# A change to a kernel

A Trainium2 kernel in Tile. Each change is traced through the code before it is run; then its result is given, and at the end why.

## The inputs

From the reference program:

~~~python
D_MODEL = 1024
BATCH = 1
SEQ = 2048
DEPTH = 1
DEC_BATCH = 1
DEC_SEQ = 64
PAST_LEN = 4096
CHUNK = 64
QBLK = 128
SB_HEADS = 8
SB_HEAD_DIM = 128
SB_WIDTH = SB_HEADS * SB_HEAD_DIM
POOL_WINDOWS = (2, 4, 8, 16)
POOL_GROUPS = len(POOL_WINDOWS)
POOL_WIDTH = D_MODEL
POOL_GROUP_DIM = POOL_WIDTH // POOL_GROUPS
POOL_BUF = max(POOL_WINDOWS) - 1
IN_COLS = 4 * SB_WIDTH + 2 * POOL_WIDTH + 2 * D_MODEL
EPS = 1e-6
kernel_name = "stickbreak_pool_gated_hybrid_step"
_drawn_inputs = setup_inputs
def setup_inputs(seed: int = 0) -> dict:
    key = jax.random.key(seed)
    ks = jax.random.split(key, 13)
    f = jnp.float32
    nrm = lambda k, s, sc: jax.random.normal(k, s, f) * sc
    return {
        "x_prompt": nrm(ks[0], (BATCH, SEQ, D_MODEL), 1.0),
        "x_sample": nrm(ks[1], (DEC_BATCH, DEC_SEQ, D_MODEL), 1.0),
        "cache_k": nrm(ks[2], (DEPTH, DEC_BATCH, PAST_LEN, SB_HEADS, SB_HEAD_DIM), 1.0),
        "cache_v": nrm(ks[3], (DEPTH, DEC_BATCH, PAST_LEN, SB_HEADS, SB_HEAD_DIM), 1.0),
        "state_pool": nrm(ks[4], (DEPTH, DEC_BATCH, POOL_BUF, POOL_WIDTH), 1.0),
        "norm_g": 1.0 + nrm(ks[5], (DEPTH, D_MODEL), 0.05),
        "w_in": nrm(ks[6], (DEPTH, D_MODEL, IN_COLS), D_MODEL ** -0.5),
        "w_pool": nrm(ks[7], (DEPTH, POOL_GROUPS, POOL_GROUP_DIM, POOL_GROUP_DIM), POOL_GROUP_DIM ** -0.5),
        "pool_scale": 1.0 + nrm(ks[8], (DEPTH, POOL_WIDTH), 0.1),
        "w_br_a": nrm(ks[9], (DEPTH, SB_WIDTH, D_MODEL), SB_WIDTH ** -0.5),
        "w_br_b": nrm(ks[10], (DEPTH, POOL_WIDTH, D_MODEL), POOL_WIDTH ** -0.5),
        "w_out": nrm(ks[11], (DEPTH, D_MODEL, D_MODEL), D_MODEL ** -0.5),
        "final_g": 1.0 + nrm(ks[12], (D_MODEL,), 0.05),
    }
def setup_inputs(seed=0):
    import zlib
    import numpy as np
    out = dict(_drawn_inputs(seed))
    spreads = {}
    factors = {'cache_k': 5.235}
    for name, (base, spread) in spreads.items():
        noise = np.random.default_rng([zlib.crc32(name.encode()), seed]).standard_normal(out[name].shape)
        drawn = base * np.exp(spread * noise) if base else spread * noise
        out[name] = __import__('jax').numpy.asarray(drawn.astype(out[name].dtype))
    for name, factor in factors.items():
        out[name] = (out[name] * factor).astype(out[name].dtype)
    return out
~~~

## The kernel

This version passes the check below. Parts that the changes do not touch are left out, as marked.

~~~python
from contextlib import ExitStack
import concourse.bass as bass
import concourse.tile as tile
from concourse import bass_utils, mybir
from concourse.masks import make_identity
from concourse._compat import with_exitstack
F32 = mybir.dt.float32
F32R = mybir.dt.float32r
AF = mybir.ActivationFunctionType
ALU = mybir.AluOpType
PSUM = bass.MemoryType.PSUM
DRAM = bass.MemoryType.DRAM
P = 128
D = 1024
KT = D // P
H = 8
DH = 128
SEQ = 2048
DEC = 64
PAST = 4096
RA = SEQ // 2 + DEC
RB = SEQ // 2
R = SEQ + DEC
WINDOWS = (2, 4, 8, 16)
BUF = 15
EPS = 1e-6
SCALE = DH ** -0.5
NEG = -1e30
OFF_Q, OFF_K, OFF_V, OFF_GA, OFF_U, OFF_GB, OFF_M = (i * 1024 for i in range(7))
GROUPS_A = ((0, 512), (512, 256), (768, 320))
GROUPS_B = ((0, 512), (512, 512))
FINE_A = ((0, 256), (256, 256), (512, 256), (768, 320))
FINE_B = ((0, 256), (256, 256), (512, 256), (768, 256))
NR = 352
WFORMS = ("b11", "b21", "t2", "t1", "t3", "b22", "t4")
# ... lines 36 to 42 left out
):
# ... lines 44 to 50 left out
    dram = ctx.enter_context(tc.tile_pool(name="dram", bufs=1, space=DRAM))
    aT_d = dram.tile([D, R], F32, name="aT_d")
    bT_d = dram.tile([D, R], F32, name="bT_d")
    gb_d = dram.tile([D, R], F32, name="gb_d")
    sm_d = dram.tile([2 * D, R], F32, name="sm_d")
    mp_d = dram.tile([D, R], F32, name="mp_d")
    m_d = dram.tile([D, R], F32, name="m_d")
    tw_d = dram.tile([3, 4, D // 2, D // 2], F32, name="tw_d")
    const = ctx.enter_context(tc.tile_pool(name="const", bufs=1))
    ident = const.tile([P, P], F32, name="ident")
    make_identity(nc, ident)
    identr = const.tile([P, P], F32R, name="identr")
    rstd = const.tile([P, 17], F32, name="rstd")
    def split(hi, lo, src, eng=None):
        if eng == "v":
            nc.vector.tensor_copy(hi, src)
        else:
            nc.scalar.copy(hi, src)
        (nc.gpsimd if eng == "g" else nc.vector).tensor_tensor(lo, src, hi.bitcast(F32), op=ALU.subtract)
    def rsqrt_of_mean(out, ss, tmp):
        v = tmp[0]
        nc.vector.tensor_scalar(v, ss, 1.0 / D, EPS, op0=ALU.mult, op1=ALU.add)
        nc.scalar.activation(tmp[1], v, AF.Sqrt)
        nc.vector.reciprocal(out, tmp[1])
        nc.vector.tensor_tensor(tmp[1], out, out, op=ALU.mult)
        nc.vector.tensor_tensor(tmp[1], tmp[1], v, op=ALU.mult)
        nc.vector.tensor_scalar(tmp[1], tmp[1], -0.5, 1.5, op0=ALU.mult, op1=ALU.add)
        nc.vector.tensor_tensor(out, out, tmp[1], op=ALU.mult)
    def row_tile(half, i):
        if half == 0 and i == 8:
            return xs, DEC
        r0 = half * 1024 + i * P
        return xp[r0:r0 + P], P
    clock = [0.0]
    waiting = []
    def mm_ns(n):
        return max(107.0, n * 0.4167)
    def defer(delay, fn):
        waiting.append((clock[0] + delay, fn))
    def settle(final=False):
        for w in [w for w in waiting if final or w[0] <= clock[0]]:
            waiting.remove(w)
            clock[0] += w[1]() or 0.0
    def run(*gens):
        gens = [[g, t, 0.0] for g, t in gens if g is not None]
        while gens:
            g = min(gens, key=lambda x: x[2] / x[1])
            try:
                ns = next(g[0])
                g[2] += ns
                clock[0] += ns
            except StopIteration:
                gens.remove(g)
            settle()
    def chain(*gs):
        for g in gs:
            yield from g
    def take(gen, ns):
        t = 0.0
        while t < ns:
            try:
                d = next(gen)
            except StopIteration:
                return
            t += d
            yield d
    with ExitStack() as front:
        pool = front.enter_context(tc.tile_pool(name="front", bufs=1, side="left"))
        psum = front.enter_context(tc.tile_pool(name="fpsum", bufs=2, space=PSUM))
        sidex = ExitStack()
        side = sidex.enter_context(tc.tile_pool(name="side", bufs=1, side="right"))
        attx = ExitStack()
        attp = attx.enter_context(tc.tile_pool(name="attp", bufs=1, side="right"))
        def stage(name):
            return side.tile([P, 528], F32, name=name, tag="st", bufs=4)
        def outgoing(name):
            return pool.tile([P, 512], F32, name=name, tag="out", bufs=3)
        mask2 = side.tile([P, DEC], F32R, name="mask2")
        ident2 = side.tile([P, DEC], F32, name="ident2")
        pscale = side.tile([P, KT], F32, name="pscale")
        icnt = side.tile([P, 16], F32, name="icnt")
        hist = side.tile([P, KT, BUF], F32, name="hist")
        shist = side.tile([P, KT, BUF], F32, name="shist")
        ss = pool.tile([P, 17], F32, name="ss")
        sq = [pool.tile([P, 17], F32, name=f"sq{i}") for i in range(2)]
        nc.vector.memset(ss, 1.0)
        nc.scalar.activation(sq[0], ss, AF.Sqrt)
        hhi = pool.tile([P, KT, RA], F32R, name="hhi")
        hlo = pool.tile([P, KT, RA], F32R, name="hlo")
        def square_sum(c, b, m, xt):
            jk = attp.tile([P, 528], F32, name="jk", tag="be", bufs=8)
            acc = pool.tile([P, 1], F32, name="acc", tag="acc", bufs=4)
            nc.scalar.activation(jk[0:m, 0:512], xt[0:m, 0:512], AF.Square,
                                 accum_out=ss[0:m, c:c + 1] if b == 0 else acc[0:m])
            if b == 1:
                nc.vector.tensor_tensor(ss[0:m, c:c + 1], ss[0:m, c:c + 1], acc[0:m], op=ALU.add)
        def root(c0, n):
            rsqrt_of_mean(rstd[:, c0:c0 + n], ss[:, c0:c0 + n], [t[:, c0:c0 + n] for t in sq])
        def load_x(half, i, b, t):
            src, m = row_tile(half, i)
            nc.sync.dma_start(t[0:m, 0:512], src[:, b * 512:(b + 1) * 512])
            return m
        def norm_gain():
            g = []
            for b in range(2):
                g.append(attp.tile([P, 528], F32, name="g_bc", tag="be", bufs=8))
                nc.sync.dma_start(g[b][:, 0:512], norm_g[0:1, b * 512:(b + 1) * 512].broadcast_to([P, 512]))
            return g
        def normalise(half, i, b, m, xt, gain):
            c = half * 9 + i
            x = xt[0:m, 0:512]
            if b and c > 1:
                nc.vector.tensor_scalar(x, x, rstd[0:m, c:c + 1], None, op0=ALU.mult)
                nc.gpsimd.tensor_tensor(x, x, gain[b][0:m, 0:512], op=ALU.mult)
            else:
                nc.vector.scalar_tensor_tensor(x, x, rstd[0:m, c:c + 1], gain[b][0:m, 0:512],
                                               op0=ALU.mult, op1=ALU.mult)
        def transposed_h(i, b, m, xt):
            tr = psum.tile([P, 512], F32, name="tr")
            trv = tr.rearrange("p (j r) -> p j r", j=4)
            for j in range(4):
                nc.tensor.transpose(trv[:, j, 0:m], xt[0:m, j * P:(j + 1) * P], ident[0:m, 0:m])
            split(hhi[:, b * 4:b * 4 + 4, i * P:i * P + m], hlo[:, b * 4:b * 4 + 4, i * P:i * P + m],
                  trv[:, :, 0:m])
            return 436.0
        x0 = {}
        gain0 = []
        def prepare_x0(i0, i1):
            for i in range(i0, i1):
                m = DEC if i == 8 else P
                if 4 <= i < 8:
                    both = attp.tile([P, 2, 512], F32, name="xt2", tag="v", bufs=4)
                for b in range(2):
                    if i < 4:
                        xt = attp.tile([P, 512], F32, name="xt", tag=("khi", "klo")[b], bufs=4)
# ... lines 186 to 198 left out
        def build_h0(i0, i1):
            for i in range(i0, i1):
                for b in range(2):
                    yield transposed_h(i, b, DEC if i == 8 else P, x0[i, b])
        def stats1():
            for i in range(8):
                for b in range(2):
                    xt = stage("xs")
                    load_x(1, i, b, xt)
                    square_sum(9 + i, b, P, xt)
                yield 1.0
            root(9, 8)
        def build_h1(i0, i1):
            gain = norm_gain()
            for i in range(i0, i1):
                for b in range(2):
                    xt = attp.tile([P, 528], F32, name="xb", tag="be", bufs=8)
                    load_x(1, i, b, xt)
                    normalise(1, i, b, P, xt, gain)
                    yield transposed_h(i, b, P, xt)
        def load_w(src, kts, width, eng=None):
            whi = pool.tile([P, kts, width], F32R, name="whi", tag="whi", bufs=2)
            wlo = pool.tile([P, kts, width], F32R, name="wlo", tag="wlo", bufs=2)
            sv = src.rearrange("(k p) c -> p k c", p=P)
            step = 512 // width
            for k in range(0, kts, step):
                raw = pool.tile([P, step, width], F32, name="raw", tag="raw", bufs=3)
                nc.sync.dma_start(raw, sv[:, k:k + step, :])
                split(whi[:, k:k + step], wlo[:, k:k + step], raw, eng)
            return whi, wlo
        def proj(groups, slabs, eng=None):
            ws = [load_w(win[:, col:col + P], KT, P, eng) for col, _ in slabs]
            for g, (c0, n) in enumerate(groups):
                for (whi, wlo), (_, evac) in zip(ws, slabs):
                    ps = psum.tile([P, 512], F32, name="pj")
# ... lines 234 to 241 left out
        def groups_of(half):
            return GROUPS_A if half == 0 else GROUPS_B
        def slab_ns(half):
            return 24 * sum(mm_ns(n) for _, n in groups_of(half))
        def gate_evac(half, dst, row, silu):
            def evac(g, c0, n, ps):
                s = outgoing("sgm")
                nc.scalar.activation(s[:, 0:n], ps[:, 0:n], AF.Sigmoid)
                if silu:
                    nc.vector.tensor_tensor(s[:, 0:n], ps[:, 0:n], s[:, 0:n], op=ALU.mult)
                r0 = half * RA + c0
                nc.sync.dma_start(dst[row:row + P, r0:r0 + n], s[:, 0:n])
            return evac
        def merge_gate(half, c):
            return (OFF_M + c * P, gate_evac(half, sm_d, c * P, False))
        def branch_gate(half, c):
            return (OFF_GB + c * P, gate_evac(half, gb_d, c * P, True))
        def pool_group(half, gi):
# ... lines 260 to 262 left out
            wraw = pool.tile([P, 2, 256], F32, name="wraw", tag="raw", bufs=3)
            nc.sync.dma_start(wraw, w_pool[0, gi].rearrange("(k p) c -> p k c", p=P))
            wphi = side.tile([P, 2, 256], F32R, name="wphi")
            wplo = side.tile([P, 2, 256], F32R, name="wplo")
            split(wphi, wplo, wraw)
            def pooled(hi, lo, t0, n, ext, start):
                cur, width = ext, 1
                while width < w:
                    nxt = side.tile([P, 528], F32, name=f"s{2 * width}")
                    c0 = BUF - w + 2 * width
                    nc.vector.tensor_tensor(nxt[:, c0:BUF + n], cur[:, c0:BUF + n],
                                            cur[:, c0 - width:BUF + n - width], op=ALU.add)
                    cur, width = nxt, width * 2
                b0 = w if start else 0
                if start:
                    nc.vector.tensor_tensor(cur[:, BUF:BUF + w], cur[:, BUF:BUF + w], icnt[:, 0:w], op=ALU.mult)
                    nc.vector.tensor_tensor(cur[:, BUF:BUF + w], cur[:, BUF:BUF + w], ext[:, BUF:BUF + w],
                                            op=ALU.subtract)
                res = cur[:, BUF + b0:BUF + n]
                nc.vector.scalar_tensor_tensor(res, res, 1.0 / w, ext[:, BUF + b0:BUF + n],
                                               op0=ALU.mult, op1=ALU.subtract)
                split(hi[:, t0:t0 + n], lo[:, t0:t0 + n], cur[:, BUF:BUF + n])
            def evac_u(s):
                c = gi * 2 + s
                def evac(g, c0, n, ps):
                    hi = side.tile([P, 512], F32R, name="phi", tag="qhi", bufs=3)
                    lo = side.tile([P, 512], F32R, name="plo", tag="qlo", bufs=3)
                    parts[s, g] = (hi, lo)
                    ext = stage("ext")
                    last = g == len(groups) - 1
                    npr = min(n, 1024 - c0)
                    if g == 0 and half == 0:
                        nc.gpsimd.memset(ext[:, 0:BUF], 0.0)
                    else:
                        nc.vector.tensor_copy(ext[:, 0:BUF], hist[:, c, :])
                    nc.scalar.copy(ext[:, BUF:BUF + npr], ps[:, 0:npr])
                    nc.vector.tensor_copy(hist[:, c, :], ext[:, npr:npr + BUF])
                    if half == 1 and last:
                        defer(2500, lambda: tail_out(c, hist[:, c, :], pool_prompt))
                    if npr < n:
# ... lines 303 to 307 left out
                        pooled(hi, lo, npr, DEC, es, False)
                    pooled(hi, lo, 0, npr, ext, half == 0 and g == 0)
                    if s == 1:
                        for t in range(2):
                            row, r0 = (gi * 2 + t) * P, half * RA + c0
                            gates[t, g] = attp.tile([P, 528], F32, name="gbl", tag="be", bufs=8)
# ... lines 314 to 317 left out
            def mapped(g, c0, n, s):
                r0 = half * RA + c0
                c = gi * 2 + s
                pb = psum.tile([P, 512], F32, name="z")
# ... lines 322 to 333 left out
        def tail_out(c, src, dst):
            tr = psum.tile([P, 512], F32, name="tr")
            nc.tensor.transpose(tr[0:BUF, 0:P], src, ident)
            t = side.tile([P, P], F32, name="tl", tag="sgs", bufs=2)
            nc.scalar.copy(t[0:BUF], tr[0:BUF, 0:P])
            nc.sync.dma_start(dst[0, 0, :, c * P:(c + 1) * P], t[0:BUF])
            return 107.0
        def constants():
            nc.vector.tensor_copy(identr, ident)
            mtmp = side.tile([P, P], F32, name="mtmp", tag="sgs", bufs=2)
            nc.gpsimd.memset(mtmp, 0.0)
            nc.gpsimd.affine_select(out=mtmp, in_=mtmp, compare_op=ALU.is_gt, fill=NEG, base=0,
                                    pattern=[[-1, P]], channel_multiplier=1)
            for src, dst in ((mtmp, mask2), (ident, ident2)):
                nc.vector.tensor_copy(dst[0:DEC], src[0:DEC, 0:DEC])
                nc.vector.tensor_copy(dst[DEC:P], src[DEC:P, DEC:P])
            for i in range(16):
                nc.gpsimd.memset(icnt[:, i:i + 1], 1.0 / (i + 1))
        def load_state():
# ... lines 353 to 357 left out
            def turned():
                tr = psum.tile([P, 512], F32, name="tr")
                for c in range(KT):
                    nc.tensor.transpose(tr[:, c * 16:c * 16 + BUF], sts[c // 4][0:BUF, c % 4 * P:(c % 4 + 1) * P],
                                        ident[0:BUF, 0:BUF])
                nc.vector.tensor_copy(shist, tr[:, 0:P].rearrange("p (c b) -> p c b", c=KT)[:, :, 0:BUF])
# ... lines 364 to 367 left out
        sq_d = [dram.tile([P, DEC], F32, name=f"sq_d{i}") for i in range(H)]
        sg_d = [dram.tile([P, DEC], F32, name=f"sg_d{i}") for i in range(H)]
        sk_d = [dram.tile([P, DEC], F32, name=f"sk_d{i}") for i in range(H)]
        sv_d = [dram.tile([DEC, P], F32, name=f"sv_d{i}") for i in range(H)]
        def kchunk():
            return (attp.tile([P, 512], F32R, name="khi", tag="khi", bufs=4),
                    attp.tile([P, 512], F32R, name="klo", tag="klo", bufs=4))
        def vchunk():
            t = attp.tile([P, 2, 512], F32R, name="v", tag="v", bufs=4)
            return t[:, 0], t[:, 1]
        def natural(src, rows, dst):
            tr = psum.tile([P, 512], F32, name="tr")
            nt = (rows + P - 1) // P
            m = min(rows, P)
            for j in range(nt):
                nc.tensor.transpose(tr[0:m, j * P:(j + 1) * P], src[:, j * m:(j + 1) * m], ident)
            nat = outgoing("nat")
            nc.scalar.copy(nat[0:m, 0:nt * P], tr[0:m, 0:nt * P])
            for t in dst:
                nc.sync.dma_start(t.rearrange("(j p) d -> p j d", p=m),
                                    nat[0:m, 0:nt * P].rearrange("p (j d) -> p j d", d=P))
            return nat
        def head_proj(half, hd, fine=False):
# ... lines 391 to 394 left out
            def staged(g, c0, n, ps):
                st = stage("kst")
                nc.scalar.copy(st[:, 0:n], ps[:, 0:n])
                return st, min(n, 1024 - c0), c0 // 512, c0 % 512
            def spill(kind, c, o, src):
                if half == 0:
                    if o == 0:
                        kvd[kind, hd, c] = dram.tile([P, 512], F32, name=f"{kind}d{hd}_{c}")
                    n = src.shape[-1]
                    nc.sync.dma_start(kvd[kind, hd, c][:, o:o + n], src)
# ... lines 405 to 413 left out
                def rows():
                    r0 = half * 1024 + c0
                    natural(st[:, 0:npr], npr, [kp[r0:r0 + npr, hd, :]])
                    if npr < n:
                        natural(st[:, npr:n], DEC, [ksm[:, hd, :]])
                    return n * 0.85
# ... lines 420 to 425 left out
                def rows():
                    r0 = half * 1024 + c0
                    nat = natural(st[:, 0:npr], npr, [vp[r0:r0 + npr, hd, :]])
                    split(vhi[:, o:o + npr], vlo[:, o:o + npr], nat[:, 0:npr], "v")
                    spill("v", c, o, nat[:, 0:npr])
                    if npr < n:
                        natural(st[:, npr:n], DEC, [vsm[:, hd, :], sv_d[hd]])
                    return n * 0.85
                defer(6500 if fine else 2500, rows)
            def evac_q(g, c0, n, ps):
                npr = min(n, 1024 - c0)
                blk, b0 = c0h + c0 // 512, c0 % 512
                if b0 == 0:
                    out["q"][blk] = (side.tile([P, 512], F32R, name="qhi", tag="qhi", bufs=3),
                                     side.tile([P, 512], F32R, name="qlo", tag="qlo", bufs=3))
                qhi, qlo = out["q"][blk]
                split(qhi[:, b0:b0 + npr], qlo[:, b0:b0 + npr], ps[:, 0:npr])
                if npr < n:
                    t = side.tile([P, P], F32, name="qsm", tag="sgs", bufs=2)
                    nc.scalar.copy(t[:, 0:DEC], ps[:, npr:n])
                    nc.sync.dma_start(sq_d[hd], t[:, 0:DEC])
            def evac_g(g, c0, n, ps):
                npr = min(n, 1024 - c0)
                blk, b0 = c0h + c0 // 512, c0 % 512
                if b0 == 0:
                    turn[0] += 1
                    out["g"][blk] = side.tile([P, 528], F32, name="sga", tag=f"s{2 << turn[0] % 4}")
# ... lines 453 to 455 left out
                if npr < n:
                    t = side.tile([P, P], F32, name="gsm", tag="sgs", bufs=2)
# ... lines 458 to 468 left out
        def strictly_causal(t, fill):
            nc.gpsimd.affine_select(out=t, in_=t, compare_op=ALU.is_gt, fill=fill, base=0,
                                    pattern=[[-1, P]], channel_multiplier=1)
        def weights_of_block(z, off, carry, diag=False, be=None):
            if be is None:
                be = attp.tile([P, 528], F32, name="be", tag="be", bufs=8)
            om = attp.tile([P, 513], F32, name="om", tag="om", bufs=3)
            nc.scalar.activation(om[:, off:512], z[:, off:512], AF.Sigmoid, scale=-SCALE)
            nc.scalar.activation(be[:, off:512], z[:, off:512], AF.Sigmoid, scale=SCALE)
            if carry is None:
                nc.gpsimd.memset(om[:, 512:513], 1.0)
            else:
# ... lines 481 to 486 left out
            nxt = attp.tile([P, 1], F32, name="carry", tag="carry", bufs=10)
# ... lines 488 to 490 left out
        def split_weights():
            t = attp.tile([P, 2, 512], F32R, name="a", tag="a", bufs=2)
            return t[:, 0], t[:, 1]
        class Stream:
            def __init__(self, half):
                self.half = half
                self.units = [(hd, qb, c, i) for hd in range(H) for qb in (2 * half + 1, 2 * half)
                              for c in range(qb, -1, -1) for i in range(4)]
                self.n = 0
                self.be = {}
                self.carry = {}
                self.split = {}
                self.att = {}
            def head_ns(self, hd):
                return sum(3 * mm_ns(P * (i + 1)) + (4 - i) * 109 + 3 * mm_ns(P * (4 - i)) if c == qb else 1732.0
                           for h_, qb, c, i in self.units if h_ == hd)
            def scores(self, n):
# ... lines 508 to 510 left out
                for cc in range(2 * self.half - 1, -1, -1):
                    if cc in out["k"]:
                        continue
                    for kind, chunk in (("k", kchunk), ("v", vchunk)):
                        raw = attp.tile([P, 512], F32, name=f"{kind}back", tag=f"{kind}raw", bufs=2)
# ... lines 516 to 522 left out
                z = psum.tile([P, 512], F32, name="z")
# ... lines 524 to 526 left out
                nc.tensor.matmul(z[:, off:512], qlo[:, qs], khi[:, 0:m], start=False, stop=True)
                be, self.carry[i] = weights_of_block(z, off, None if diag else self.carry[i], diag)
                self.be[hd, qb, c, i] = (be, off)
                return 3 * mm_ns(m)
            def transposes(self, n):
                hd, qb, c, j = self.units[n]
                i0 = j if c == qb else 0
                tr = psum.tile([P, 512], F32, name="tr")
                for i in range(i0, 4):
                    be, off = self.be[hd, qb, c, i]
                    nc.tensor.transpose(tr[:, i * P:(i + 1) * P], be[:, off + j * P:off + (j + 1) * P], ident)
                ahi, alo = self.split[n] = split_weights()
                s = slice(i0 * P, 512)
                split(ahi[:, s], alo[:, s], tr[:, s])
                return 109.0 * (4 - i0)
            def products(self, n):
                hd, qb, c, j = self.units[n]
                vhi, vlo = heads[self.half, hd]["v"][c]
                ahi, alo = self.split.pop(n)
                first, last = c == qb and j == 0, c == 0 and j == 3
                if first:
                    self.acc = psum.tile([P, 512], F32, name="att")
# ... lines 549 to 551 left out
                nc.tensor.matmul(self.acc[:, s], vlo[:, js], ahi[:, s], start=False, stop=False)
                nc.tensor.matmul(self.acc[:, s], vhi[:, js], alo[:, s], start=False, stop=last)
                if last:
                    o = outgoing("ao")
                    nc.scalar.copy(o, self.acc)
# ... lines 557 to 560 left out
            def steps(self, hd):
                end = len(self.units)
                while self.n < end + 5 and (hd is None or (self.n < end and self.units[self.n][0] == hd)):
                    n = self.n
                    self.n += 1
                    if n < end:
                        yield self.scores(n)
                    if 0 <= n - 4 < end:
                        yield self.transposes(n - 4)
                    if 0 <= n - 5 < end:
                        yield self.products(n - 5)
        def sample_stream():
            units = [(hp, c) for hp in range(H // 2) for c in range(PAST // 512, -1, -1)]
            NEW = PAST // 512
            st = {}
            qs, gs, accs, carry = {}, {}, {}, {}
            def keys(n):
# ... lines 578 to 580 left out
                if c == NEW:
                    t = attp.tile([P, 2, 2, DEC], F32, name="sin", bufs=1)
# ... lines 583 to 585 left out
                    gs[hp] = attp.tile([P, 2, DEC], F32, name="sgin", bufs=2)
                    for hh in range(2):
                        nc.sync.dma_start(gs[hp][:, hh, :], sg_d[2 * hp + hh])
                    q2 = [attp.tile([P, 2, P], F32R, name=nm, bufs=1) for nm in ("q2", "q2h")]
# ... lines 590 to 601 left out
                for e in range(2):
                    raw = attp.tile([P, 2, 2 * P], F32, name="kraw", bufs=2)
# ... lines 604 to 606 left out
                for hh in range(2):
                    tr = psum.tile([P, 512], F32, name="tr")
# ... lines 609 to 614 left out
            def scores(n):
# ... lines 616 to 622 left out
                be = attp.tile([P, 528], F32, name="be", tag="be", bufs=8)
                for hh in range(2):
                    khi, klo = ks[hh]
                    z = psum.tile([P, 512], F32, name="z")
                    nc.tensor.matmul(z[:, off:512], q2[:, hh, :], khi[:, 0:m], start=True, stop=False)
                    nc.tensor.matmul(z[:, off:512], q2h[:, hh, :], klo[:, 0:m], start=False, stop=not new)
                    if new:
                        nc.tensor.matmul(z[:, off:512], identr, mask2, start=False, stop=True)
                    own = slice(hh * DEC, (hh + 1) * DEC)
                    nc.scalar.copy(be[own, off:512], z[P - DEC - hh * DEC:P - hh * DEC, off:512])
                    nc.vector.tensor_tensor(be[own, off:512], z[own, off:512], be[own, off:512], op=ALU.add)
                be, carry[0] = weights_of_block(be, off, None if new else carry[0], be=be)
                vs = []
                for e in range(1 if new else 2):
                    raw = attp.tile([P, 2, 2 * P], F32, name="vraw", bufs=2)
                    v = attp.tile([P, 2, 2, 2, P], F32R, name="v2", tag="v", bufs=4)
# ... lines 639 to 650 left out
            def transposes(n):
# ... lines 652 to 655 left out
                tr = psum.tile([P, 512], F32, name="tr")
                for j in range(nt):
                    nc.tensor.transpose(tr[0:m, j * P:(j + 1) * P], be[:, off + j * m:off + (j + 1) * m], ident)
                a = attp.tile([P, 4, 2, 2, DEC], F32R, name="a2", tag="a", bufs=2)
# ... lines 660 to 663 left out
            def products(n):
                hp, c = units[n]
                a, vs, m, nt = st.pop(n)
                if c == NEW:
                    accs[0] = psum.tile([P, 512], F32, name="att")
                acc = accs[0]
                for j in range(nt):
                    for hh in range(2):
                        nc.tensor.matmul(acc[:, hh * 256:(hh + 1) * 256],
                                         a[0:m, j, hh].rearrange("p s q -> p (s q)"),
                                         vs[j // 2][0:m, j % 2, hh].rearrange("p s d -> p (s d)"),
                                         start=c == NEW and hh == 0, stop=c == 0 and j == nt - 1 and hh == 1)
                if c == 0:
                    parts = []
                    for hh in range(2):
                        o = side.tile([P, P], F32, name="as", tag="sgs", bufs=2)
                        nc.scalar.copy(o, acc[:, hh * 256:hh * 256 + P])
                        nc.vector.tensor_tensor(o, acc[:, hh * 256 + P:(hh + 1) * 256], o, op=ALU.add)
                        parts.append(o)
                    def done():
                        tr = psum.tile([P, 512], F32, name="tr")
                        for hh in range(2):
                            nc.tensor.matmul(tr[:, hh * DEC:(hh + 1) * DEC], parts[hh], ident2, start=True, stop=True)
                        o2 = outgoing("as2")
                        nc.vector.tensor_tensor(o2[:, 0:P], tr[:, 0:P], gs[hp].rearrange("p h q -> p (h q)"),
                                                op=ALU.mult)
                        for hh in range(2):
                            k = 2 * hp + hh
                            nc.sync.dma_start(aT_d[k * P:(k + 1) * P, 1024:RA], o2[:, hh * DEC:(hh + 1) * DEC])
                        return 109.0
# ... lines 694 to 705 left out
        SAMPLE_NS = 32 * 3070.0 + 4 * 1500.0
        def heads_phase(half, first):
            att = Stream(half)
            pns = 4 * slab_ns(half)
            run((first, pns))
            for hd in range(H - 1):
                run((att.steps(hd), att.head_ns(hd)), (head_proj(half, hd + 1), pns),
                    (stats1(), 8.0) if half == 0 and hd == 2 else (None, 0))
                if half == 0 and hd == 2:
                    load_state()
            settle(True)
            return chain(att.steps(H - 1), att.steps(None)), att.head_ns(H - 1) + 6000.0
        fine_ns = 2 * 24 * mm_ns(256)
        first = head_proj(0, 0, True)
# ... lines 720 to 756 left out
        wright = ctx.enter_context(tc.tile_pool(name="wright", bufs=1, side="right"))
        rform = ctx.enter_context(tc.tile_pool(name="rform", bufs=1, side="right"))
        wpool = {nm: wright for nm in WFORMS[:4]}
        weights = (w_br_a[0], w_br_b[0], w_out[0])
        def kept_tile(name):
            return rform.tile([P, 2, NR], F32, name=name, tag="kept", bufs=4)
        def differences(t):
            return ((0, t["b11"], t["b12"], t["b11"]), (2, t["b12"], t["b22"], t["b12"]),
                    (1, t["b22"], t["b22"], t["b11"]), (3, t["b21"], t["b21"], t["b22"]))
        def weight_sums(i):
            for k in range(4):
                t = {}
                for nm, r, c in (("b11", 0, 0), ("b12", 0, 1), ("b22", 1, 1), ("b21", 1, 0)):
                    t[nm] = kept_tile("ws").rearrange("p a b -> p (a b)")[:, 0:512]
                    nc.gpsimd.dma_start(t[nm], weights[i][r * 512 + k * P:r * 512 + (k + 1) * P, c * 512:(c + 1) * 512])
                for j, out, x, y in differences(t):
                    nc.gpsimd.tensor_tensor(out, x, y, op=ALU.subtract)
                    nc.gpsimd.dma_start(tw_d[i, j, k * P:(k + 1) * P, :], out)
                yield 1.0
        def sums_step(i, k):
            t = {}
            for h in range(2):
                r = h * 512 + k * P
                raw = wright.tile([P, 2, 512], F32, name="wraw", bufs=2)
# ... lines 781 to 783 left out
            def compute():
                for j, out, x, y in differences(t):
                    nc.vector.tensor_tensor(out, x, y, op=ALU.subtract)
                    nc.gpsimd.dma_start(tw_d[i, j, k * P:(k + 1) * P, :], out)
            return compute
        def pinned(ins, pin):
            if pin:
                tc.keep_in_program_order(ins)
        def form_half(i, nm, k, pin=False):
# ... lines 793 to 797 left out
            raw = wright.tile([P, 2, 512], F32, name="wraw", bufs=2)
            pinned(nc.sync.dma_start(raw, src[k * P:(k + 2) * P].rearrange("(k p) c -> p k c", p=P)), pin)
            def halves():
                if k == 0:
                    wf[i, nm] = [wpool[nm].tile([P, 4, 512], F32R, name=f"{nm}{part}") for part in ("hi", "lo")]
                hi, lo = (t[:, k:k + 2] for t in wf[i, nm])
                pinned(nc.scalar.copy(hi, raw), pin)
                pinned(nc.vector.tensor_tensor(lo, raw, hi.bitcast(F32), op=ALU.subtract), pin)
            return halves
        def forms(i, nms, pin=False):
            todo = [(nm, k) for nm in nms for k in (0, 2)]
            ahead = [form_half(i, *h, pin) for h in todo[:2]]
            yield 1.0
            for n in range(len(todo)):
                ahead.pop(0)()
                if n + 2 < len(todo):
                    ahead.append(form_half(i, *todo[n + 2], pin))
                yield 1.0
        def row_form():
            return [rform.tile([P, 4, NR], F32R, name=nm, bufs=2) for nm in ("rhi", "rlo")]
        wf, rf = {}, {}
        def before_closing():
            yield from weight_sums(0)
            yield from weight_sums(1)
            for p in range(2):
                hi, lo = rf[p] = row_form()
                for k in (0, 2):
                    raw = wright.tile([P, 2, 512], F32, name="wraw", bufs=2)
                    src = aT_d[p * 512 + k * P:p * 512 + (k + 2) * P, 0:NR].rearrange("(k p) r -> p k r", p=P)
                    nc.sync.dma_start(raw[:, :, 0:NR], src)
                    split(hi[:, k:k + 2], lo[:, k:k + 2], raw[:, :, 0:NR])
                    yield 1.0
            yield from forms(0, ("b11", "b21", "t1", "t2"), True)
# ... lines 831 to 833 left out
    wleft = ctx.enter_context(tc.tile_pool(name="wleft", bufs=1, side="left"))
    wpool.update((nm, wleft) for nm in WFORMS[4:])
    def product(ps, stat, mov, first, cols, rows):
        for k in range(4):
            nc.tensor.matmul(ps, stat[0][:, k, cols], mov[0][:, k, rows], start=first and k == 0, stop=False,
                             skip_group_check=True)
            nc.tensor.matmul(ps, stat[0][:, k, cols], mov[1][:, k, rows], start=False, stop=False,
                             skip_group_check=True)
            nc.tensor.matmul(ps, stat[1][:, k, cols], mov[0][:, k, rows], start=False, stop=k == 3,
                             skip_group_check=True)
    E = mybir.EngineType
    bpsum = ctx.enter_context(tc.tile_pool(name="bpsum", bufs=2, space=PSUM))
    ahead = {}
    def kept(ps, name):
        t = kept_tile(name)
        if len(ps.shape) == 2:
            t = t.rearrange("p a b -> p (a b)")[0:ps.shape[0], 0:ps.shape[1]]
        nc.scalar.copy(t, ps)
        return t
    pairs = [(half * RA + i * P, half * 1024 + i * P) for half in range(2) for i in range(0, 8, 2)]
    merged, of, s34 = {}, {}, {}
    def fetch(n):
        r0 = pairs[n][0]
        merged[n] = [pool.tile([P, 4, 256], F32, name=nm) for nm in ("mt", "mb")]
        for h in range(2):
            nc.sync.dma_start(merged[n][h], m_d[h * 512:(h + 1) * 512, r0:r0 + 256].rearrange("(k p) r -> p k r", p=P))
    def residual(src, m):
        xt = pool.tile([P, D], F32, name="xo", bufs=4)
        nc.sync.dma_start(xt[0:m], src)
        return xt
    def residuals(n):
        r = pairs[n][1]
        return [residual(xp[r + i * P:r + (i + 1) * P], P) for i in range(2)]
    def blocks(n):
        top, bot = merged[n]
        return top[:, :, 0:P], bot[:, :, 0:P], top[:, :, P:], bot[:, :, P:]
    def group(n, names, srcs):
        hi, lo = (t.rearrange("p a b -> p (a b)")[:, 0:len(names) * 512].rearrange("p (j k c) -> p j k c", k=4, c=P)
                  for t in row_form())
        for j, (nm, src) in enumerate(zip(names, srcs)):
            split(hi[:, j], lo[:, j], src)
            of[n, nm] = (hi[:, j], lo[:, j])
    def out_a(n):
        r11, r12, r21, r22 = blocks(n)
        group(n, ("a11", "a12"), (r11, r12))
    def sum_tile(name):
        t = gates.tile([P, 2, NR], F32, name=name, tag="mp", bufs=3)
        return t.rearrange("p a b -> p (a b)")[:, 0:512].rearrange("p (k c) -> p k c", k=4)
    def out_b(n):
        r11, r12, r21, r22 = blocks(n)
        s1, s2 = sum_tile("s1"), sum_tile("s2")
        s34[n] = [kept_tile(nm).rearrange("p a b -> p (a b)")[:, 0:512].rearrange("p (k c) -> p k c", k=4)
                  for nm in ("s3", "s4")]
        nc.vector.tensor_tensor(s1, r21, r22, op=ALU.add)
        nc.vector.tensor_tensor(s2, s1, r11, op=ALU.subtract)
        group(n, ("s2", "s1"), (s2, s1))
        nc.vector.tensor_tensor(s34[n][0], r11, r21, op=ALU.subtract)
        nc.vector.tensor_tensor(s34[n][1], r12, s2, op=ALU.subtract)
    def out_c(n):
        group(n, ("s3", "s4"), s34.pop(n))
    def out_d(n):
        t = wright.tile([P, 2, 512], F32R, name="a22", tag="wraw", bufs=2)
        of[n, "a22"] = [t[:, j].rearrange("p (k c) -> p k c", k=4) for j in range(2)]
        split(*of[n, "a22"], blocks(n)[3])
    with tc.manual_schedule(engines={E.PE, E.DVE, E.Activation, E.SP}):
        gates = ctx.enter_context(tc.tile_pool(name="gates", bufs=1, side="left"))
        rowx = ExitStack()
        rowp = rowx.enter_context(tc.tile_pool(name="rowp", bufs=1, side="left"))
# ... lines 902 to 905 left out
        def load_rows(s, nm):
            i, t, _ = order[s]
            src = (aT_d, bT_d)[i]
            a, b = int(nm[1]) - 1, int(nm[2]) - 1
            raws[nm] = rowp.tile([P, 4, NR], F32, name=nm)
            r0 = (2 * t + a) * NR
            nc.sync.dma_start(raws[nm], src[b * 512:(b + 1) * 512, r0:r0 + NR].rearrange("(k p) r -> p k r", p=P))
        def sum3():
            raws["s3"] = rowp.tile([P, 4, NR], F32, name="s3")
            nc.vector.tensor_tensor(raws["s3"], raws["r11"], raws["r21"], op=ALU.subtract)
        def sum12():
            nc.vector.tensor_tensor(raws["r21"], raws["r21"], raws["r22"], op=ALU.add)
            nc.vector.tensor_tensor(raws["r11"], raws["r21"], raws["r11"], op=ALU.subtract)
        def sum4():
            nc.vector.tensor_tensor(raws["r12"], raws["r12"], raws["r11"], op=ALU.subtract)
        def make(s):
            if s < len(order):
                rf[s] = row_form()
                split(rf[s][0], rf[s][1], raws[("r11", "r12", "r11", "r21", "s3", "r12", "r22")[order[s][2]]])
        def where(n):
            i, t, a, c = leave[n]
            return i, c, slice((2 * t + a) * NR, (2 * t + a + 1) * NR)
        def load_gate(n):
            if n < len(leave):
                i, c, rs = where(n)
                sgs_[n] = gates.tile([P, 2, NR], F32, name="sg", bufs=5)
                r0 = i * D + c * P
                nc.sync.dma_start(sgs_[n], sm_d[r0:r0 + 2 * P, rs].rearrange("(j p) r -> p j r", p=P))
        def load_other(n):
            if n < len(leave) and leave[n][0]:
                i, c, rs = where(n)
                mps[n] = gates.tile([P, 2, NR], F32, name="mp", bufs=3)
                nc.sync.dma_start(mps[n], mp_d[c * P:(c + 2) * P, rs].rearrange("(j p) r -> p j r", p=P))
        count = [0]
        def emit(src, other, hold=False):
            n = count[0]
            count[0] += 1
            i, c, rs = where(n)
            sg = sgs_.pop(n)
            if other is not None:
                nc.vector.tensor_tensor(other, src, other, op=ALU.add)
                src = other
            nc.vector.tensor_tensor(sg, src, sg, op=ALU.mult)
            def leaves():
                if i:
                    nc.vector.tensor_tensor(sg, sg, mps.pop(n), op=ALU.add)
                nc.gpsimd.dma_start((mp_d, m_d)[i][c * P:(c + 2) * P, rs].rearrange("(j p) r -> p j r", p=P), sg)
                load_other(n + 2)
                load_gate(n + 3)
            if hold:
                return leaves
            leaves()
        when = {}
        for i, base, nms, at in ((0, 2, WFORMS[4:], [5, 6, 7, 8, 9, 10]),
# ... lines 960 to 962 left out
            for h in at:
                when.setdefault(h, []).append(None)
        sums_at = {11 + 4 * k: k for k in range(4)}
        def weights_at(h):
            if h - 2 in sums_at:
                pending.pop()()
            for w in when.get(h, ()):
                if w is not None:
                    wnext[0] = forms(*w)
                next(wnext[0])
            if h in sums_at:
                pending.append(sums_step(2, sums_at[h]))
        pending = []
        wnext = [None]
        for nm in ("r21", "r11", "r22"):
            load_rows(0, nm)
        for n in range(3):
# ... lines 980 to 983 left out
        for s, (i, t, p) in enumerate(order):
            r = rf.pop(s)
            more = s - p + 7 < len(order)
            for cc in range(2):
                if p == 0:
                    xs_[cc] = bpsum.tile([P, 2, 512], F32, name="x")
                elif p in (1, 3):
                    ys_[cc] = bpsum.tile([P, 2, 512], F32, name="y")
# ... lines 992 to 1009 left out
                elif s + 1 < len(order):
                    emit(out, None)
                elif cc == 0:
                    held = emit(out, None, True)
                    out_a(0)
                else:
                    tail = emit(out, None, True)
                    held()
                    out_b(0)
                    tail()
                if cc == 1:
                    make(s + 2)
                    if p == 0:
                        sum4()
                    if more and p == 5:
                        sum3()
                    if more and p == 6:
                        sum12()
                if not more and (p, cc) == (4, 1):
                    rowx.close()
                    pool = ctx.enter_context(tc.tile_pool(name="back", bufs=1, side="left"))
                    fetch(0)
                weights_at(2 * s + cc)
                if more and (p, cc) in ((2, 0), (3, 0), (5, 0), (5, 1)):
                    load_rows(s + 7 - p, {2: "r11", 3: "r21", 5: ("r12", "r22")[cc]}[p])
                if not more and (p, cc) == (5, 1):
                    xts = residuals(0)
        left, right, whole, cols = slice(0, 512), slice(512, 1024), slice(0, 512), slice(0, P)
        g_bc = []
        done = []
        def norm_sums(i):
            xt, m, _ = done[i]
            for b in range(2):
                jk = pool.tile([P, 512], F32, name="bjk")
                nc.scalar.activation(jk[0:m], xt[0:m, b * 512:(b + 1) * 512], AF.Square,
                                     accum_out=acc[b][0:m, i:i + 1])
        def norm_root(n=2, m=P):
            nc.vector.tensor_tensor(acc[0][0:m, 0:n], acc[0][0:m, 0:n], acc[1][0:m, 0:n], op=ALU.add)
            nc.vector.tensor_scalar(acc[2][0:m, 0:n], acc[0][0:m, 0:n], 1.0 / D, EPS, op0=ALU.mult, op1=ALU.add)
            nc.scalar.activation(acc[3][0:m, 0:n], acc[2][0:m, 0:n], AF.Sqrt)
        def norm_scale(n=2, m=P):
# ... lines 1051 to 1053 left out
            nc.vector.tensor_tensor(tmp, tmp, v, op=ALU.mult)
            nc.vector.tensor_scalar(tmp, tmp, -0.5, 1.5, op0=ALU.mult, op1=ALU.add)
            nc.vector.tensor_tensor(out, out, tmp, op=ALU.mult)
            for i in range(n):
# ... lines 1058 to 1063 left out
        def join(xt, bs, ps, other):
            if other is None:
                nc.vector.tensor_tensor(xt[:, bs], ps, xt[:, bs], op=ALU.add)
                return
            nc.vector.tensor_tensor(other, ps, other, op=ALU.add)
            if n:
                nc.vector.tensor_tensor(xt[:, bs], xt[:, bs], other, op=ALU.add)
            else:
                late.append((xt, bs, other))
        def add_late():
            while late:
                xt, bs, other = late.pop(0)
                nc.vector.tensor_tensor(xt[:, bs], xt[:, bs], other, op=ALU.add)
        late = []
        def accumulator(nm):
            return bpsum.tile([P, 2, 512], F32, name=nm)[:, 0]
        for n, (_, r) in enumerate(pairs):
            wo = {nm: wf.get((2, nm)) for nm in WFORMS}
            f = {nm: of.pop((n, nm)) for nm in ("a11", "a12", "s2", "s1")}
            last = n + 1 == len(pairs)
            x = accumulator("x")
            product(x, f["a11"], wo["b11"], True, cols, whole)
            x1 = kept(x, "x1")
            if n:
                norm_sums(1)
            else:
                weights_at(85)
# ... lines 1091 to 1098 left out
            f.update((nm, of.pop((n, nm))) for nm in ("s3", "s4"))
            if not last:
                fetch(n + 1)
            else:
                tail = [pool.tile([P, 4, 256], F32, name=nm) for nm in ("mt", "mb")]
                for h in range(2):
                    src = m_d[h * 512:(h + 1) * 512, 1024:RA].rearrange("(k p) r -> p k r", p=P)
                    nc.sync.dma_start(tail[h][:, :, 0:DEC], src)
            product(x, f["s2"], wo["t2"], False, cols, whole)
            x2 = kept(x, "x2")
            if n:
# ... lines 1110 to 1112 left out
            y = accumulator("y")
            product(y, f["s1"], wo["t1"], True, cols, whole)
            x5 = kept(y, "x5")
            if n == 0:
                weights_at(88)
                out_d(0)
                wo["t4"] = wf[2, "t4"]
                acc = [pool.tile([P, 2], F32, name=f"acc{i}") for i in range(5)]
                for b in range(2):
                    t = gates.tile([P, 2, NR], F32, name="fg_bc", tag="sg", bufs=5)
                    g_bc.append(t.rearrange("p a b -> p (a b)")[:, 0:512])
                    nc.sync.dma_start(g_bc[b], final_g.rearrange("(a d) -> a d", a=1)[:, b * 512:(b + 1) * 512].broadcast_to([P, 512]))
            if n and not last:
                out_a(n + 1)
            if last:
                both = row_form()
                for h in range(2):
# ... lines 1130 to 1132 left out
            join(xts[1], right, x, x5)
            nxt = residuals(n + 1) if not last else [residual(xs, DEC)]
            product(y, f["s4"], wf[2, "b22"], False, cols, whole)
            join(xts[0], right, y, x2)
            if n == 0:
                out_a(1)
            add_late()
            done = [(xts[i], P, yp[r + i * P:r + (i + 1) * P]) for i in range(2)]
            if not last:
                out_b(n + 1)
            product(x, of.pop((n, "a22")), wo["t4"], False, cols, whole)
            norm_sums(0)
            join(xts[1], left, x, None)
            if not last:
                out_d(n + 1)
            xts = nxt
        xt = xts[0]
        norm_sums(1)
        norm_root()
        for b, terms in enumerate((((0, "b11"), (1, "b21")), ((0, "b11"), (0, "t1"), (1, "b22")))):
# ... lines 1153 to 1165 left out
            t = kept(ps[DEC:P], "low")
            nc.vector.tensor_tensor(xt[0:DEC, bs], t, xt[0:DEC, bs], op=ALU.add)
            nc.vector.tensor_tensor(xt[0:DEC, bs], ps[0:DEC], xt[0:DEC, bs], op=ALU.add)
        norm_sums(0)
        norm_root(1, DEC)
        norm_scale(1, DEC)
_INS = ['x_prompt', 'x_sample', 'cache_k', 'cache_v', 'state_pool', 'norm_g', 'w_in', 'w_pool',
        'pool_scale', 'w_br_a', 'w_br_b', 'w_out', 'final_g']
_OUTS = [((1, SEQ, D), 'float32'), ((1, DEC, D), 'float32'),
         ((1, 1, SEQ, H, DH), 'float32'), ((1, 1, SEQ, H, DH), 'float32'), ((1, 1, BUF, D), 'float32'),
         ((1, 1, DEC, H, DH), 'float32'), ((1, 1, DEC, H, DH), 'float32'), ((1, 1, BUF, D), 'float32')]
def kernel(**inputs):
# ... lines 1178 to 1184 left out
    for name in _INS:
        a = _np.ascontiguousarray(inputs[name])
        arrays[f"in_{name}_dram"] = a
        args.append(nc.dram_tensor(f"in_{name}_dram", a.shape, _mybir.dt.from_np(a.dtype), kind="ExternalInput").ap())
    for i, (shape, dtype) in enumerate(_OUTS):
        dt = _mybir.dt.from_np(_np.dtype(dtype))
        args.append(nc.dram_tensor(f"out_{i}_dram", shape, dt, kind="ExternalOutput").ap())
# ... lines 1192 to 1197 left out
~~~

## The check

Each version is built for the chip and then run in the instruction-level simulator with its race detector on. The run must end, and the outputs must be finite and agree with the reference within bounds. A version can fail by a data race, a semaphore race, a deadlock, NaN or inf, wrong values, a read of memory that it has not written, or a refusal by the build. The simulator fills memory that was never written with NaN and refuses most reads of bytes that still belong to an earlier tile. Tile gives a tile its slot at its first write; tiles of one tag take their slots in the order in which the code first writes them, while other ready work may be reordered; a deadlock over slots is found when the kernel is built.

## Change 1, to the kernel above

~~~diff
--- before.py
+++ after.py
@@ -879,12 +879,15 @@
     def sum_tile(name):
         t = gates.tile([P, 2, NR], F32, name=name, tag="mp", bufs=3)
         return t.rearrange("p a b -> p (a b)")[:, 0:512].rearrange("p (k c) -> p k c", k=4)
-    def out_b(n):
+    def out_b(n, held=None):
         r11, r12, r21, r22 = blocks(n)
-        s1, s2 = sum_tile("s1"), sum_tile("s2")
+        s1 = sum_tile("s1")
         s34[n] = [kept_tile(nm).rearrange("p a b -> p (a b)")[:, 0:512].rearrange("p (k c) -> p k c", k=4)
                   for nm in ("s3", "s4")]
         nc.vector.tensor_tensor(s1, r21, r22, op=ALU.add)
+        if held:
+            held()
+        s2 = sum_tile("s2")
         nc.vector.tensor_tensor(s2, s1, r11, op=ALU.subtract)
         group(n, ("s2", "s1"), (s2, s1))
         nc.vector.tensor_tensor(s34[n][0], r11, r21, op=ALU.subtract)
@@ -1014,8 +1017,7 @@
                     out_a(0)
                 else:
                     tail = emit(out, None, True)
-                    held()
-                    out_b(0)
+                    out_b(0, held)
                     tail()
                 if cc == 1:
                     make(s + 2)
@@ -1084,6 +1086,9 @@
             x = accumulator("x")
             product(x, f["a11"], wo["b11"], True, cols, whole)
             x1 = kept(x, "x1")
+            if n == 1:
+                norm_sums(0)
+                out_d(1)
             if n:
                 norm_sums(1)
             else:
@@ -1136,14 +1141,15 @@
             join(xts[0], right, y, x2)
             if n == 0:
                 out_a(1)
-            add_late()
             done = [(xts[i], P, yp[r + i * P:r + (i + 1) * P]) for i in range(2)]
             if not last:
                 out_b(n + 1)
+            add_late()
             product(x, of.pop((n, "a22")), wo["t4"], False, cols, whole)
-            norm_sums(0)
+            if n:
+                norm_sums(0)
             join(xts[1], left, x, None)
-            if not last:
+            if n and not last:
                 out_d(n + 1)
             xts = nxt
         xt = xts[0]
~~~

### Trace

1. The diff, hunk by hunk.
 - `out_b(n, held=None)`: s1 is taken and written, `held()` runs if given, then s2 is taken. Tag "mp" (3 slots, `gates`) and tag "kept" (4 slots, `rform`) are involved.
 - In the closing loop, `held(); out_b(0)` becomes `out_b(0, held)`; `tail()` still follows.
 - At n == 1, after `x1 = kept(x, "x1")`, there is a new `norm_sums(0)` and `out_d(1)` (tag "wraw", 2 slots; `merged[1]`; `acc`; `bjk`).
 - `add_late()` moves from before `done = ...` to after `out_b(n + 1)` (DVE; "kept" tiles in `late`).
 - `norm_sums(0)` at the end of an iteration runs only for n > 0.
 - `out_d(n + 1)` at the end of an iteration runs only for n > 0.

2. Does `out_b(0, held)` overfill tag "mp"? Call the last two emits N-2 and N-1. Around the call the tag holds `mps[N-2]`, `mps[N-1]`, s1 and s2, four tiles for three slots. `mps[N-3]` was read last by its own `leaves()`, called inside its emit. DVE order is now: write s1 (slot of N-3), `held()` reads `mps.pop(N-2)` in `tensor_tensor(sg, sg, mps.pop(n), op=ALU.add)`, then s2 is written (slot of N-2). `tail()` reads `mps[N-1]`, which keeps the third slot. Inside `held()`, `load_other(n + 2)` and `load_gate(n + 3)` fall outside `len(leave)` and allocate nothing. Every slot that is needed has its last reader earlier on DVE. It closes.

3. Does `held` resolve to the right closure? The cc == 0 trip sets `held = emit(out, None, True)`; the cc == 1 trip passes it as an argument. The inner `n` of `leaves` is emit's own local. The other call, `out_b(n + 1)`, leaves the default None. Closed by the names.

4. Does s1 read bytes of `m_d` that `held()` has not stored? `fetch(0)` takes columns 0:256, and the held store covers columns `rs` of the last row block, up to the end of the 2112 rows. There is no overlap, and the position of `fetch(0)` is unchanged.

5. Does `norm_sums(0)` at n == 1 see the right tile? `done` is assigned in iteration 0 from that iteration's `xts` and reassigned only near the end of iteration 1. The n=0 tiles receive `add_late()` and `join(xts[1], left, x, None)` before iteration 1 begins. `acc` is created in the n == 0 branch. `norm_sums(0)` writes column 0 and `norm_sums(1)` column 1, both through ACT in order, and each column is written once per pair. The root lies in lines left out after this point (`if n:`), behind both sums. Closed.

6. Is a22 for n=1 made before it is used, and does its slot come free? The product pops `(1, "a22")` late in iteration 1, after the new `out_d(1)`. The source is `blocks(1)[3]`; `fetch(2)`, which reuses mt and mb in a pool of one buffer, is written after `out_d(1)`, so the reader precedes the reuse. Tag "wraw" has two slots: a22(0) holds one until the product at the end of n=0, and the other belonged to a form load already consumed. No "wraw" allocation is printed between `out_d(0)` and `out_d(1)`. `split` uses an ACT copy and a DVE subtract from SBUF to SBUF, legal operands. For n = 1 and later, `out_d(n + 1)` still runs at the end of the iteration. Nothing fails here.

7. The moved `add_late()`. `join` at n == 0 with a non-None `other` does `tensor_tensor(other, ps, other, op=ALU.add)` and then `late.append((xt, bs, other))`. The tile `other` therefore has another reader: the add inside `add_late()`. Printed joins at n = 0: `join(xts[1], right, x, x5)` and `join(xts[0], right, y, x2)` put x5 and x2 in `late`. `join(xts[1], left, x, None)` puts in nothing. The fourth quarter of the output, `xts[0]` left, is joined in lines left out; x1, the a11·b11 product, has no other printed reader, and that quarter is a11·b11 + a12·b21. So x1 is the third entry by the arithmetic of the printed terms, although the call itself is not printed.

8. How many "kept" slots are held then? `kept_tile` says `tag="kept", bufs=4`. Sequence in iteration 0: s3(0) and s4(0) from `out_b(0)`, then x1, x2, x5, then s3(1) and s4(1) from `out_b(1)`. Slots by hand: s3(0) in 0, s4(0) in 1, x1 in 2, x2 in 3. `out_c(0)` splits s3(0) and s4(0) (`s34.pop(n)`), freeing 0 and 1. x5 goes into 0. At `out_b(1)`, x1, x2 and x5 still have their `add_late()` reads to come; one slot, 1, is free.

9. Does `out_b(1)` need both tiles before `add_late()`? Its last two DVE instructions are `tensor_tensor(s34[n][0], r11, r21, ...)` and `tensor_tensor(s34[n][1], r12, s2, ...)`. The first takes slot 1. The second needs a fourth slot beyond the three held: five live tiles over four slots. The release of x1, x2 or x5 comes only with the adds in `add_late()`, written after `out_b(1)` on the same engine.

10. Could the scheduler move `add_late()` ahead of the s4 write? The body stands under `tc.manual_schedule(engines={E.PE, E.DVE, E.Activation, E.SP})`, so DVE keeps the written order. The s4 write waits for a release that sits behind it on DVE. Before the change, `add_late()` preceded `out_b`, so three tiles were freed and s3 and s4 both fitted. Later iterations do not matter, since `join` adds directly when n > 0.

11. Could the count be one lower? If x1 were released early by an unseen line, live tiles would be x2, x5, s3 and s4, exactly four, and it would fit. The only printed `add_late()` calls and the definition of `join` give no such release, and x1 must be consumed through a join with its tile as `other`. This is the remaining uncertainty.

12. Weighing: the mp rotation, the moved `norm_sums` and the moved `out_d` close. The moved `add_late()` makes s4(1) on DVE wait for a "kept" slot held by tiles whose last reader comes later on DVE. That holds on every schedule with DVE in program order, and is expected to be reported as a slot deadlock when the kernel is built, before any value is computed.

Verdict before the run: it deadlocks (chance of passing: 8 in 100).

### Result

The version deadlocked.

~~~text
DeadlockException: Deadlock detected!
Tile s4_27337 (needed by I-27348, InstTensorTensor from kernel.py::894) is waiting for a slot of tag 'kept' of pool 'rform' (bufs=4); all of that tag's slots are held by s3_27336, x1_27216, x2_27264, x5_27283.
Tile mb_27416 (needed by I-27418, InstDMACopy from kernel.py::859) is waiting for a slot of tag 'mb' (without tag= or offset=, a tile's tag is its name) of pool 'back' (bufs=1); all of that tag's slots are held by mb_27249.
If the tiles on a line above must be live at the same time, raise bufs= for their tag or give some of them another tag.
  line 1198, in kernel: with _tile.TileContext(nc) as tc:
~~~

## Trying a fix

Steps 8 to 10 found it: s4_27337 is written by out_b(1) on DVE, and x1_27216, x2_27264 and x5_27283 await add_late() behind it. The mb_27416 line follows, since s4 still has to read r12 from mb_27249. Those adds must precede the s3 write.

~~~diff
--- before.py
+++ after.py
@@ -1144,6 +1144,5 @@
             done = [(xts[i], P, yp[r + i * P:r + (i + 1) * P]) for i in range(2)]
             if not last:
-                out_b(n + 1)
-            add_late()
+                out_b(n + 1, add_late)
             product(x, of.pop((n, "a22")), wo["t4"], False, cols, whole)
             if n:
~~~

The late adds now run after the s1 write and before s2, still later than before the change, so three kept slots are free of DVE waits when s3 and s4 are written. `late` fills only at n == 0, which is not the last pair, so no add is lost. Tag mp, the row forms and the early out_d(1) keep their counts. The risk left is a fault in the new n == 1 lines that the deadlock hid. Chance of passing: 90 in 100.

The patched version passed the check.

The run confirms that with the deferred adds after s1 the build finds no slot deadlock; the patched version was not run on a chip. The patch cures the fault, giving up the adds' place behind the rest of `out_b(1)`. "Those adds must precede the s3 write" is false: s3_27336 held the fourth slot, so only the s4 write needs a release ahead of it, and by the count one of the adds would give it. By the same count, any place between `group(...)` and the s4 write would also do.

## Why change 1 failed

Under `tc.manual_schedule(engines={E.PE, E.DVE, E.Activation, E.SP})` a DVE write cannot wait for a slot whose last reader is written later on DVE. The rule rests on the printed `bufs=4` and on the order that the schedule keeps.

Before the change, `add_late()` stood ahead of `out_b(n + 1)`, so the deferred tiles had their last reads before either new tile was first written.

On a chip. The build stops while the instructions are being ordered, so no program exists and nothing reaches a chip.

The trace in hindsight. The trace's verdict was right, by the right cause, in steps 8 to 10. Step 7 rested on left-out lines for x1's join, and step 11 kept that doubt open; the message settles it by naming x1 among the holders. It settles step 8's set of holders too, though not which slot each one had. Step 9 miscounts in one phrase: s3(1) takes the fourth slot, so s4(1) needs a fifth, as the step's own total of five tiles over four slots says. Step 10's reading of `manual_schedule` agrees with the result, but the message does not state the DVE order. The patched version keeps the `held` order, the new `norm_sums(0)` and `out_d(1)`, and it passed with them together, which agrees with steps 2 to 6.

To carry over. When a change moves the last reads of tiles later on an engine kept in program order, count the live tiles of their tag at every first write now standing ahead of those reads, against `bufs`.
